# A change to a kernel

A Trainium2 kernel in raw Bass. Each change is traced through the code before it is run; then its result is given, and at the end why.

## The inputs

From the reference program:

~~~python
D_MODEL = 1024
BATCH = 1
SEQ = 512
DEPTH = 1
DEC_BATCH = 8
DEC_SEQ = 1
PAST_LEN = 2048
PAGE_SIZE = 128
MLA_HEADS = 8
D_NOPE = 128
D_ROPE = 64
D_QK = D_NOPE + D_ROPE
D_V = 128
D_LATENT = 512
ROPE_THETA = 10000.0
Q_BLOCK = 128
D_INNER = 2 * D_MODEL
SSM_HEADDIM = 64
SSM_HEADS = D_INNER // SSM_HEADDIM
SSM_GROUPS = 4
D_STATE = 128
CONV_W = 4
CONV_DIM = D_INNER + 2 * SSM_GROUPS * D_STATE
SSD_CHUNK = 128
PEER_HEADS = 8
N_KEYS = 128
N_EXPERTS = N_KEYS * N_KEYS
D_KEY = 256
PEER_TOPK = 16
TOK_BLOCK = 128
N_ADA = 6
EPS = 1e-6
IN_SPLITS = (MLA_HEADS * D_QK, D_LATENT, D_ROPE, D_INNER, CONV_DIM, SSM_HEADS, D_MODEL, D_MODEL)
IN_DIM = sum(IN_SPLITS)
IN_OFFSETS = tuple(int(v) for v in np.cumsum(IN_SPLITS)[:-1])
kernel_name = "hybrid_mla_ssd_peer_adaln_step"
~~~

The reference program's inputs, by name, type and shape:

~~~text
x_prompt: float32 [1, 512, 1024]
x_sample: float32 [8, 1, 1024]
c_prompt: float32 [1, 1024]
c_sample: float32 [8, 1024]
cache_ckv: float32 [1, 160, 128, 512]
cache_kpe: float32 [1, 160, 128, 64]
page_table: int32 [8, 16]
state_conv: float32 [1, 8, 3, 3072]
state_ssm: float32 [1, 8, 32, 64, 128]
w_ada: float32 [1, 1024, 6144]
b_ada: float32 [1, 6144]
g_mix: float32 [1, 1024]
w_in: float32 [1, 1024, 9312]
g_q: float32 [1, 192]
g_ckv: float32 [1, 512]
w_uk: float32 [1, 512, 8, 128]
w_uv: float32 [1, 512, 8, 128]
g_k: float32 [1, 192]
conv_w: float32 [1, 4, 3072]
conv_b: float32 [1, 3072]
dt_bias: float32 [1, 32]
a_log: float32 [1, 32]
d_skip: float32 [1, 32]
g_ssm: float32 [1, 2048]
w_br_a: float32 [1, 1024, 1024]
w_br_b: float32 [1, 2048, 1024]
w_out: float32 [1, 1024, 1024]
g_ffn: float32 [1, 1024]
peer_wq: float32 [1, 1024, 2048]
peer_keys1: float32 [1, 8, 128, 128]
peer_keys2: float32 [1, 8, 128, 128]
peer_u: float32 [1, 16384, 1024]
peer_v: float32 [1, 16384, 1024]
~~~

## The kernel

This version passes the check below. Parts that the changes do not touch are left out, as marked.

~~~python
from contextlib import ExitStack, contextmanager
import numpy as np
import concourse.bass as bass
from concourse import mybir
F32 = mybir.dt.float32
I32 = mybir.dt.int32
F32R = mybir.dt.float32r
U32 = mybir.dt.uint32
ALU = mybir.AluOpType
ACT = mybir.ActivationFunctionType
X = mybir.AxisListType.X
P = 128
# ... lines 13 to 15 left out
TS = 8
T = TP + TS
TT = TP // P
H = 8
NOPE, ROPE, DV, LAT = 128, 64, 128, 512
DQK = NOPE + ROPE
KL = LAT // P
PAST, PAGE = 2048, 128
NT = PAST // PAGE
DI, HD, SH, G, N = 2048, 64, 32, 4, 128
# ... lines 26 to 28 left out
CW = 4
PH, NK, DK, TK = 8, 128, 256, 16
SL = PH * TK
IN = H * DQK + LAT + ROPE + DI + CD + SH + 2 * D
EPS = 1e-6
HALF = T // 2
# ... lines 35 to 46 left out
    def sb(self, name, shape, dt=F32):
        return self.ctx.enter_context(self.nc.sbuf_tensor(f"{self.tag}_{name}", shape, dt))
# ... lines 49 to 54 left out
    before = nc.snapshot_sems()
# ... lines 56 to 82 left out
class AdaWeights:
# ... lines 84 to 92 left out
        at, n, b = self.columns[j], len(self.w), j % 2
# ... lines 94 to 108 left out
    def copy(self, act, j, ps):
# ... lines 110 to 112 left out
        act.activation(self.quarters[:, j % 2, :], ps, ACT.Copy).then_inc(self.copied, 1)
# ... lines 114 to 122 left out
def conditioned(nc, A, K, S, h_hi, h_lo, ahead, W, ps, psP, spare, held):
    with ExitStack() as ctx:
# ... lines 125 to 130 left out
        ss, ms, rms, rstd = (m.sb(n, [P, TT + 1]) for n in ("ss", "ms", "rms", "rstd"))
        mul, add = m.sb("mul", [P, KD, TS + 1]), m.sb("add", [P, KD, TS + 1])
# ... lines 133 to 145 left out
        def _(sp):
# ... lines 147 to 156 left out
            for to, of in ahead:
                sp.dma_start(to, of).then_inc(ahead_in, 16)
# ... lines 159 to 208 left out
        def _(act):
            ada.copy(act, 0, psA[:, 0, :])
            act.wait_ge(x_in, 32)
            for t, n in enumerate(tiles):
                if t:
                    act.wait_ge(summed, t)
                act.activation(squares[0:n, :], x[0:n, t, :], ACT.Square, accum_out=ss[0:n, t:t + 1]).then_inc(summed, 1)
# ... lines 216 to 219 left out
            for t, n in enumerate(tiles):
                act.activation(x[0:n, t, :], x[0:n, t, :], ACT.Copy, scale=rstd[0:n, t:t + 1]).then_inc(normed, 1)
# ... lines 222 to 225 left out
            def rounded_rows(first, end):
                for k in range(first, end):
                    act.wait_ge(h_made, k + 1)
                    act.activation(h_hi[:, k, :], xT[:, k, :], ACT.Copy).then_inc(rounded, 1)
# ... lines 230 to 232 left out
        def _(dve):
# ... lines 234 to 263 left out
            dve.tensor_scalar(ms[:, 0:TT], ss[:, 0:TT], 1.0 / D, EPS, ALU.mult, ALU.add).then_inc(meaned, 1)
            dve.tensor_scalar(ms[0:TS, TT:NT_], ss[0:TS, TT:NT_], 1.0 / D, EPS, ALU.mult, ALU.add).then_inc(meaned, 1)
            dve.wait_ge(rooted, 2)
            dve.reciprocal(rstd[:, 0:TT], rms[:, 0:TT]).then_inc(inverted, 1)
            dve.reciprocal(rstd[0:TS, TT:NT_], rms[0:TS, TT:NT_]).then_inc(inverted, 1)
# ... lines 269 to 286 left out
def lower(dve, hi, lo, x, hi_made, lo_made, value):
    dve.wait_ge(hi_made, value)
    dve.tensor_tensor(lo, x, hi.bitcast(F32), ALU.subtract).then_inc(lo_made, 1)
# ... lines 290 to 294 left out
class ProjectionWeights:
    def __init__(self, nc, n, chunks):
        self.chunks = chunks
        self.w, self.hi, self.lo = n.sb("w", [P, 2, KD, P]), n.sb("w_hi", [P, 4, KD, P], F32R), n.sb("w_lo", [P, 4, KD, P], F32R)
# ... lines 299 to 310 left out
    def round(self, pool, c):
        if c < len(self.chunks):
# ... lines 313 to 318 left out
            pool.tensor_copy(self.hi[:, c % 4], self.w[:, c % 2]).then_inc(self.rounded, 1)
# ... lines 320 to 346 left out
class AttentionInputs:
# ... lines 348 to 350 left out
        self.raw, self.sq = spaced(0), spaced(KL * T)
        self.kpeT, self.kpe_sw = n.sb("kpeT", [ROPE, T]), n.sb("kpe_sw", [ROPE, T])
# ... lines 353 to 366 left out
    def load_latents(self, sp, A, proj):
        sp.dma_start(self.raw, proj[C_CKV:C_CKV + KL].rearrange("c p t -> p c t")).then_inc(self.ckv_in, 16)
        sp.dma_start(self.g_ckv[:, :], A["g_ckv"].rearrange("l (k p) -> p (l k)", p=P), allow_slow_non_contiguous=True).then_inc(self.ckv_in, 16)
    def load_key_weights(self, sp, A, half):
        at = slice(half * KL // 2, (half + 1) * KL // 2)
        sp.dma_start(self.w_uk[:, at], A["w_uk"].rearrange("l (k p) h d -> p (l k) (h d)", p=P)[:, at]).then_inc(self.w_uk_in, 16)
    def load_rope(self, sp, A, proj):
        half = ROPE // 2
        sp.dma_start(self.kpeT[:, :], proj[C_KPE, 0:ROPE, :]).then_inc(self.rope_in, 16)
        sp.dma_start(self.kpe_sw[0:half, :], proj[C_KPE, half:ROPE, :]).then_inc(self.rope_in, 16)
        sp.dma_start(self.kpe_sw[half:ROPE, :], proj[C_KPE, 0:half, :]).then_inc(self.rope_in, 16)
        for at in (0, ROPE):
            sp.dma_start(self.cos[at:at + ROPE, :], A["rope_cos"]).then_inc(self.rope_in, 16)
            sp.dma_start(self.sin[at:at + ROPE, :], A["rope_sin"]).then_inc(self.rope_in, 16)
    def load_queries(self, sp, A, proj):
        half = ROPE // 2
        q_rows = proj.rearrange("c p t -> (c p) t")[0:H * DQK]
        heads, pairs = q_rows.rearrange("(h r) t -> r h t", h=H), q_rows.rearrange("(i e r) t -> e r i t", e=2, r=DQK)
        sp.dma_start(self.q_n[:], heads[0:NOPE]).then_inc(self.q_in, 16)
        for e in range(2):
            at = e * ROPE
            sp.dma_start(self.q_r[at:at + ROPE], pairs[e, NOPE:DQK, :, 0:TP]).then_inc(self.q_r_in, 16)
            sp.dma_start(self.q_sw[at:at + half], pairs[e, NOPE + half:DQK, :, 0:TP]).then_inc(self.q_r_in, 16)
            sp.dma_start(self.q_sw[at + half:at + ROPE], pairs[e, NOPE:NOPE + half, :, 0:TP]).then_inc(self.q_r_in, 16)
        sp.dma_start(self.w_uv, A["w_uv"].rearrange("l (k p) h d -> p (l k) (h d)", p=P)).then_inc(self.w_uv_in, 16)
    def load_samples(self, sp, A, proj):
        half = ROPE // 2
        heads = proj.rearrange("c p t -> (c p) t")[0:H * DQK].rearrange("(h r) t -> r h t", h=H)
        sp.dma_start(self.qs_r[:], heads[NOPE:DQK, :, TP:T]).then_inc(self.qs_in, 16)
        sp.dma_start(self.qs_sw[0:half], heads[NOPE + half:DQK, :, TP:T]).then_inc(self.qs_in, 16)
        sp.dma_start(self.qs_sw[half:ROPE], heads[NOPE:NOPE + half, :, TP:T]).then_inc(self.qs_in, 16)
        column = lambda ap: ap.rearrange("(p a) -> p a", a=1)
        for n, r, g in ((self.gq_n, self.gq_r, A["g_q"]), (self.gk_n, self.gk_r, A["g_k"])):
            sp.dma_start(n[:, :], column(g[0, 0:NOPE])).then_inc(self.gains_in, 16)
            for at in (0, ROPE):
                sp.dma_start(r[at:at + ROPE, :], column(g[0, NOPE:DQK])).then_inc(self.gains_in, 16)
def attention(nc, A, K, L, I, proj, oT, spare, outs, yT, g_ssm, y_sq):
    with ExitStack() as ctx:
        m = Mem(nc, ctx, "att")
        NTL = TT + 1
        ckvT = m.sb("ckvT", [P, KL, T])
        rstd = m.sb("rstd", [P, 2, HALF])
        turned_k, turned_s = m.sb("turned_k", [ROPE, T]), m.sb("turned_s", [ROPE, H, TS])
        kpe_tok, kpe_sq, kss = m.sb("kpe_tok", [P, NTL, ROPE]), m.sb("kpe_sq", [P, ROPE]), m.sb("kss", [P, NTL])
# ... lines 411 to 415 left out
        key_sq, ss, root_k, rk = m.sb("key_sq", [P, H, NOPE]), *(m.sb(k, [P, H]) for k in ("ss", "root_k", "rk"))
# ... lines 417 to 429 left out
        bank = [m.ps(f"bank{b}", [P, 512]) for b in range(8)]
# ... lines 431 to 446 left out
        def _(sp):
# ... lines 448 to 455 left out
            sp.dma_start(outs["ckv_s"][0, :, 0, :], L["ckv_new"][:, :]).then_inc(kpe_stored, 16)
# ... lines 457 to 477 left out
        def _(pe):
# ... lines 479 to 586 left out
            pe.wait_ge(latent, 1)
# ... lines 588 to 616 left out
            pe.matmul(new, I.kpeT[:, TP:T], L["q_rope"][0:ROPE, :, :].rearrange("p b h -> p (b h)"), start=False, stop=True).then_inc(new_scored, 1)
# ... lines 618 to 637 left out
        def _(act):
            def copy_weights(h):
                act.wait_ge(w_turned, h + 1)
                act.activation(w_ukT[:, h, :], bank[4 + h % 2][:, :], ACT.Copy).then_inc(w_copied, 1)
# ... lines 642 to 649 left out
            def root(t):
                n = rows(t)
                act.wait_ge(k_meaned, t + 1)
                act.activation(root_k[0:n, :], ss[0:n, :], ACT.Sqrt, scale=1.0 / DQK, bias=K["eps"][0:n, :]).then_inc(k_rooted, 1)
            def copy_values(t):
                act.wait_ge(valued, t + 1)
                act.activation(v[:, t, 0:512], bank[2][:, :], ACT.Copy)
                act.activation(v[:, t, 512:1024], bank[3][:, :], ACT.Copy).then_inc(v_copied, 1)
            def copy_latents(t):
# ... lines 659 to 662 left out
                act.activation(out, bank[7][0:rows(t), :], ACT.Copy).then_inc(c_copied, 1)
# ... lines 664 to 668 left out
            def copy_probs(h):
                for n, (b, at, w) in enumerate(((4, 0, 512), (5, 512, 512), (6, 1024, 256))):
                    act.wait_ge(p_turned, 3 * h + n + 1)
                    act.activation(probsT[:, at:at + w], bank[b][:, 0:w], ACT.Copy).then_inc(p_copied, 1)
            def keep(h):
                act.wait_ge(weighed, h + 1)
                act.activation(oT[:, h * T:h * T + TP], bank[7][:, :], ACT.Copy).then_inc(kept, 1)
# ... lines 676 to 690 left out
            act.activation(kpe_tok[:, 0:TT, :].rearrange("p t d -> p (t d)"), bank[6][:, 0:TT * ROPE], ACT.Copy).then_inc(kpe_copied, 1)
            act.activation(kpe_tok[0:TS, TT, :], bank[6][0:TS, TT * ROPE:NTL * ROPE], ACT.Copy).then_inc(kpe_copied, 1)
# ... lines 693 to 695 left out
            for t in range(NTL):
# ... lines 697 to 699 left out
                act.activation(kpe_sq[0:n, :], kpe_tok[0:n, t, :], ACT.Square, accum_out=kss[0:n, t:t + 1]).then_inc(kpe_summed, 1)
# ... lines 701 to 705 left out
            act.activation(q_sum, bank[6][:, :], ACT.Copy).then_inc(q_moved, 1)
# ... lines 707 to 731 left out
        def _(dve):
# ... lines 733 to 738 left out
            def mean(t):
# ... lines 740 to 745 left out
                dve.tensor_scalar(ss[0:n, :], ss[0:n, :], kss[0:n, t:t + 1], None, ALU.add).then_inc(k_meaned, 1)
# ... lines 747 to 768 left out
            def shares(h):
                dve.wait_ge(exped, TT * (h + 1))
                then(dve.reciprocal(share[:, :], total[:, :]))
                for q in range(TT):
                    at = slice(PACK[q], PACK[q] + (q + 1) * P)
# ... lines 774 to 776 left out
            then(dve.reciprocal(rstd[:, :, :], rstd[:, :, :]))
            for k in range(KL):
                last = dve.scalar_tensor_tensor(halves(ckvT[:, k, :]), halves(I.raw[:, k, :]), I.g_ckv[:, k:k + 1], rstd[:, :, :], ALU.mult, ALU.mult)
            last.then_inc(latent, 1)
            dve.wait_ge(I.rope_in, 112)
            for at in (0, ROPE):
                rows_ = slice(at, at + ROPE // 2)
                then(dve.tensor_scalar(I.sin[rows_, :], I.sin[rows_, :], -1.0, None, ALU.mult))
            rope(I.kpeT[:, :], I.kpe_sw[:, :], turned_k[:, :], I.cos[0:ROPE, :], I.sin[0:ROPE, :]).then_inc(k_roped, 1)
# ... lines 786 to 804 left out
            dve.scalar_tensor_tensor(L["q_rope"][0:ROPE, :, :].rearrange("p b h -> p h b"), I.qs_r[:, :, :], gg_r[0:ROPE, :], rs[0:ROPE, :, :], ALU.mult, ALU.mult)
# ... lines 806 to 814 left out
            for j in range(2):
                dve.wait_ge(s_turned, j + 1)
                for k in range(KL):
                    last = dve.tensor_copy(L["q_lat"][:, k, :, 4 * j:4 * j + 4].rearrange("p b g -> p g b"),
# ... lines 819 to 835 left out
            then(dve.tensor_tensor(L["new"][:, :, :], bank[2][0:TS, 0:TS * H].rearrange("p (b h) -> p b h", h=H),
                                   rk[0:TS, :].unsqueeze(1).to_broadcast([TS, TS, H]), ALU.mult))
            dve.tensor_tensor(L["new"][:, :, :], L["new"][:, :, :], mask[:, :, :], ALU.add).then_inc(newed, 1)
# ... lines 839 to 854 left out
def convolution(nc, A, K, S, W, FIRST, h_hi, h_lo, proj, outs, psP, ps):
    with ExitStack() as ctx:
        m = Mem(nc, ctx, "cnv")
        NB = 3
        params = m.sb("params", [P, KC, NP])
        raw, y = m.sb("raw", [P, NB, CW - 1 + T]), m.sb("y", [P, NB, T])
# ... lines 861 to 878 left out
        def _(pool):
            pool.memset(raw[:, :, 0:CW - 1], 0.0).then_inc(padded, 1)
# ... lines 881 to 892 left out
        def _(pe):
            def turn_rows(c):
# ... lines 895 to 897 left out
                pe.transpose(psR[:, c // 4 % 2, (c % 4) * P:(c % 4 + 1) * P], raw[:, c % NB, TP:], K["ident"][:, :]).then_inc(rows_turned, 1)
# ... lines 899 to 905 left out
        def _(act):
# ... lines 907 to 909 left out
            for c in range(KC + 1):
                if c < KC:
# ... lines 912 to 917 left out
                    act.activation(raw[:, s, CW - 1:].rearrange("p (s t) -> p s t", s=2), ps[:, c % 2, :, 0:HALF], ACT.Copy).then_inc(drained, 1)
                    act.wait_ge(drained, c + 1)
                    act.activation(y[:, s, 0:TP], raw[:, s, 0:TP], ACT.Identity, scale=params[:, c, NR:NR + 1],
# ... lines 921 to 926 left out
                if c and c % 4 == 0:
                    g = c // 4 - 1
                    cols = slice(g * 512, (g + 1) * 512)
# ... lines 930 to 934 left out
            act.activation(S["dt_raw"][:, :].rearrange("p (s t) -> p s t", s=2), ps[0:SH, KC % 2, :, 0:HALF], ACT.Copy).then_inc(drained, 1)
            act.activation(y[ROPE:P, 0, :].rearrange("p (s t) -> p s t", s=2), ps[ROPE:P, KC % 2, :, 0:HALF], ACT.Copy).then_inc(drained, 1)
# ... lines 937 to 939 left out
        def _(dve):
# ... lines 941 to 947 left out
            for c in range(KC):
# ... lines 949 to 951 left out
                for t in range(1, CW):
                    tap = params[:, c, NR + t:NR + t + 1]
                    dve.scalar_tensor_tensor(y[:, s, 0:TP], raw[:, s, t:t + TP], tap, y[:, s, 0:TP], ALU.mult, ALU.add)
                    held_t = params[:, c, t:NR:CW - 1] if t < CW - 1 else raw[:, s, CW - 1 + TP:]
# ... lines 956 to 967 left out
def prompt_scan(nc, A, K, S, W, FIRST, h_hi, h_lo, proj, acs_dram, outs, shared, I, ps):
# ... lines 969 to 971 left out
    with ExitStack() as ctx:
# ... lines 973 to 983 left out
        bank = [m.ps(f"bank{b}", [P, 512]) for b in range(4)]
# ... lines 985 to 1007 left out
        TOKENS, CB, Y, GROWTH, USES = 0, 5, 6, 10, 14
# ... lines 1009 to 1054 left out
        def _(pool):
            for n in range(2, GATES):
                W.round(pool, FIRST + n)
            for to, of in PAIRED[:BY_POOL]:
                pool.wait_ge(squared, max(z_order.index(to), z_order.index(of)) + 1)
                pool.tensor_tensor(z_of[to], z_of[to], z_of[of], ALU.add).then_inc(paired, 1)
            pool.wait_ge(paired, BY_POOL)
        @block.tensor
        def _(pe):
# ... lines 1064 to 1068 left out
            for c in range(TT):
                at = slice(c * P, (c + 1) * P)
# ... lines 1071 to 1084 left out
                for q in range(4):
# ... lines 1086 to 1090 left out
                    for h in range(8 * q, 8 * q + 8):
                        to = bank_of(c, Y + q)[HD * (h % 2):HD * (h % 2) + HD, (h // 2 % 4) * P:(h // 2 % 4 + 1) * P]
                        last = pe.matmul(to, x_tok[:, h * HD:(h + 1) * HD], seg[:, h, :], start=True, stop=(c == 0))
                        if c:
                            last = pe.matmul(to, state[:, h * HD:(h + 1) * HD], ce[:, h, :], start=False, stop=True)
# ... lines 1096 to 1111 left out
        def _(act):
            def drain(n):
# ... lines 1114 to 1116 left out
                act.activation(out[:, n % 2].rearrange("p (s t) -> p s t", s=2), ps_of(n)[:, :, 0:HALF], ACT.Copy).then_inc(drained, 1)
# ... lines 1118 to 1123 left out
            for c in range(TT):
                for q in range(5):
# ... lines 1126 to 1130 left out
                    act.activation(x_tok[:, q * 512:(q + 1) * 512] if q < 4 else b_tok[:, :], bank_of(c, TOKENS + q)[:, :], ACT.Copy).then_inc(copied, 1)
# ... lines 1132 to 1153 left out
            act.activation(I.sq, I.raw, ACT.Square).then_inc(I.raw_sq, 1)
# ... lines 1155 to 1157 left out
        def _(dve):
# ... lines 1159 to 1169 left out
            for c in range(TT):
                at = slice(c * P, (c + 1) * P)
# ... lines 1172 to 1230 left out
            for to, of in PAIRED[BY_POOL:]:
                dve.wait_ge(squared, max(z_order.index(to), z_order.index(of)) + 1)
                dve.tensor_tensor(z_of[to], z_of[to], z_of[of], ALU.add).then_inc(paired_last, 1)
            dve.wait_ge(paired_last, KI // 2 - BY_POOL)
        return [z_of[to] for to, _ in PAIRED]
def sample_scan(nc, A, K, S, W, FIRST, h_hi, h_lo, proj, acs_dram, outs, I, ps):
    ORDER = 9
    with ExitStack() as ctx:
# ... lines 1239 to 1249 left out
        NB = 2
# ... lines 1251 to 1275 left out
        def _(act):
# ... lines 1277 to 1282 left out
            for c, chunk in enumerate(CHUNKS):
# ... lines 1284 to 1286 left out
                act.activation(out[:, c % 2].rearrange("p (s t) -> p s t", s=2), ps_of(c)[:, :, 0:HALF], ACT.Copy if chunk < C_Z else ACT.Silu).then_inc(drained, 1)
# ... lines 1288 to 1293 left out
                if c == TURN + 3:
                    act.wait_ge(acs_stored, 16)
                    for q in range(4):
                        heads = slice(q * SH // G, (q + 1) * SH // G)
# ... lines 1298 to 1350 left out
        def _(dve):
# ... lines 1352 to 1389 left out
            for b in range(TS):
# ... lines 1391 to 1396 left out
                for g in range(G):
                    ks = slice(4 * g, 4 * g + 4)
# ... lines 1399 to 1404 left out
                for g in range(G):
                    ks = slice(4 * g, 4 * g + 4)
# ... lines 1407 to 1416 left out
def merge(nc, A, K, proj, x, x_lo, mT, parts, ada_dram):
    with ExitStack() as ctx:
# ... lines 1419 to 1451 left out
        def _(pe):
            def branch(c, outs, first, ks):
                pe.wait_ge(W.lowered, c + 1)
                for k in range(KD):
                    if c < 3:
                        pe.wait_ge(lowered, KD * c + k + 1)
                    for out, cols in outs:
                        last = products(pe, out, (W.hi[:, c % 4, k, :], W.lo[:, c % 4, k, :]), (x_hi[:, ks + k, cols], x_lo[:, ks + k, cols]),
                                        first and k == 0, not first and k == KD - 1 or ks == KI and k == KD - 1)
                last.then_inc(W.multiplied, 1)
            for d in range(KD):
                b = d % 2
                halves = [(psB[:, b, s, 0:HALF], slice(s * HALF, (s + 1) * HALF)) for s in range(2)]
                if d >= 2:
                    pe.wait_ge(used, d - 1)
                branch(3 * d, [(psA[:, b, :], slice(0, TP))], True, KI)
# ... lines 1468 to 1476 left out
        def _(act):
# ... lines 1478 to 1485 left out
            def round_x(first, end):
                for k in ORDER[first:end]:
                    act.activation(x_hi[:, k, 0:width(k)], x[:, k, 0:width(k)], ACT.Copy).then_inc(rounded, 1)
# ... lines 1489 to 1502 left out
        def _(dve):
# ... lines 1504 to 1507 left out
            def split_x(first, end):
                for n, k in enumerate(ORDER[first:end]):
                    at = slice(0, width(k))
# ... lines 1511 to 1535 left out
GS = 4
# ... lines 1537 to 1543 left out
PAGES = TS * NT
QW = H
WX = QW + H * NOPE + QW
# ... lines 1547 to 1557 left out
    s2, v, at, at_f, cand, cand2, best, j, part, part_f, hot, picked, exps, total, count = (find[k] for k in (
        "s2", "v", "at", "at_f", "cand", "cand2", "best", "j", "part", "part_f", "hot", "picked", "exps", "total", "count"))
# ... lines 1560 to 1608 left out
def experts(nc, A, K, L, parts, shared, D_, outs):
    with ExitStack() as ctx:
        m = Mem(nc, ctx, "mix")
        h2, gate2 = m.sb("h2", [P, 2, D]), m.sb("gate2", [P, D])
        ids, gate = m.sb("ids", [P, TT, SL], I32), m.sb("gate", [P, TT, SL])
        dots, coef = m.sb("dots", [P, 2, SL]), m.sb("coef", [P, 2, SL])
        sc = m.sb("sc", [P, UNITS, 2, NK])
        find = search_buffers(m)
        ss2, ms2, rms2, rstd2 = (m.sb(n, [P, TT]) for n in ("ss2", "ms2", "rms2", "rstd2"))
        ss, kss, raw = m.sb("ss", [P, 2, NT, H]), m.sb("kss", [P, 2, NT]), m.sb("raw", [P, 2, NT, H])
        rstd, s = m.sb("rstd", [P, NT, H]), m.sb("s", [P, NT + 1, 32])
        top, top_row, diag8 = m.sb("top", [P, H]), m.sb("top_row", [H, 1]), m.sb("diag8", [H, H])
# ... lines 1621 to 1626 stand in the diff
        s_s = m.sb("s_s", [P, 2, NK])
        ids_s, gate_s = m.sb("ids_s", [P, TK], I32), m.sb("gate_s", [P, TK])
        ids_half, gate_half = m.sb("ids_half", [P, EXTRA], I32), m.sb("gate_half", [P, EXTRA])
# ... lines 1630 to 1641 left out
        with ExitStack() as middle:
# ... lines 1643 to 1646 left out
            ckvT, kpeT = e.sb("ckvT", [P, 2, KL, P]), e.sb("kpeT", [2 * ROPE, 2, P])
# ... lines 1648 to 1667 left out
        keys_s = shared[:, 0:2048].rearrange("p (s h n) -> p s h n", s=2, h=PH)
        keysT_s = shared[:, 2048:4096].rearrange("p (j n) -> p j n", j=2 * PH)
# ... lines 1670 to 1675 stand in the diff
        half_normed = S("half_normed")
        gate1p_in, res_summed, x1_made, mul_made = S("gate1p_in"), S("res_summed"), S("x1_made"), S("mul_made")
# ... lines 1678 to 1684 left out
        u_in, u_used = [S(f"u_in{k}") for k in range(UR)], [S(f"u_used{k}") for k in range(UR)]
        v_in, v_used = [S(f"v_in{k}") for k in range(VR)], [S(f"v_used{k}") for k in range(VR)]
# ... lines 1687 to 1693 stand in the diff
             "lowered", "exped_p", "sums_made", "sums_spread", "shared", "weighed", "o_copied", "o_turned", "o_made"))
        (uv_in, a_in, out_in, gate1_in, scale_in, shift_in, muls_made, x1s_in, wqs_in, keyss_in, gate2s_in) = (S(n) for n in (
# ... lines 1696 to 1709 left out
        score_of = lambda unit: sc[:, unit]
        page_rows = lambda r: ckv[:, r, :] if r < NPG - SHARED else ckv_shared[:, r - (NPG - SHARED), :]
        ring = lambda g: (g + NPG - SHARED) % NPG
        rope_rows = lambda g: o_raw[:, g * ROPE:(g + 1) * ROPE] if g < SHARED else kpe[:, ring(g), :]
        rope_pair = lambda g: o_raw[:, g * ROPE:(g + 2) * ROPE] if g < SHARED else kpe[:, ring(g):ring(g) + 2, :].rearrange("p r c -> p (r c)")
        w_out_k = lambda k: (w_out_lo if k < KD // 2 else w_out_hi)[:, k % (KD // 2), :]
        wo_k = lambda k: (w_lo if k < KD // 2 else w_hi)[:, k % (KD // 2), :]
        FIRST = 3
        steps = [(h, (0,)) for h in range(FIRST)] + [(h, tuple(range(TT))) for h in range(FIRST, PH)] + [(h, tuple(range(1, TT))) for h in range(FIRST)]
        score_groups = [[[t for t in tiles if t // 2 == c] for c in range(2) if any(t // 2 == c for t in tiles)] for _, tiles in steps]
# ... lines 1720 to 1728 left out
        end = [page_slot[(q + 1) * NT - 1] + PAGE_LAG for q in range(TS)]
# ... lines 1730 to 1750 left out
        def _(sp):
# ... lines 1752 to 1792 left out
            sp.wait_ge(res_summed, 2 * TT)
            sp.dma_start(wx[:, :, QW:QW + H * NOPE], heads("w_uk")).then_inc(wx_in, 16)
            def load_page(g):
# ... lines 1796 to 1802 stand in the diff
                if n >= len(steps) - 4:
                    for g in range(2 * (n - len(steps) + 4), 2 * (n - len(steps) + 4) + 2):
                        load_page(g)
            sp.wait_ge(scored, len(steps))
            for g in range(SHARED, PAGES):
                if g >= NPG:
                    sp.wait_ge(weighed, (g - NPG) // NT + 1)
# ... lines 1810 to 1840 left out
        def _(pool):
            def hold(sem, value):
                pool.wait_ge(sem, value)
                pool.sem_inc(held, 1)
            pool.iota(find["count_i"][:, :], pattern=[[1, TK]], base=0, channel_multiplier=0).then_inc(counted, 1)
            pool.memset(s[:, :, :], 0.0).then_inc(zeroed, 1)
# ... lines 1847 to 1852 stand in the diff
                    pool.memset(q_wide[:, :, :, :], 0.0).then_inc(wide_zeroed, 1)
                if x < NSLOT + EXTRA:
                    if x % TK == 0 and x < NSLOT:
# ... lines 1856 to 1870 left out
        def _(pe):
# ... lines 1872 to 1892 left out
            def choose(n):
                tiles = steps[n][1]
                cols = slice(tiles[0] * P, (tiles[-1] + 1) * P)
# ... lines 1896 to 1898 left out
                to = bank[5 if n < FIRST else 1]
                for side in range(2):
                    last = pe.transpose(to[:, side * P:(side + 1) * P], keys[:, n % 2, side, :], K["ident"][:, :])
# ... lines 1902 to 1932 left out
            def turn(g):
# ... lines 1934 to 1939 left out
                if g % 2 == 0:
                    after(pe, rope_copied, g // 2)
                    pe.transpose(psK[:, 0:P], rope_pair(g), K["ident"][:, :]).then_inc(rope_turned, 1)
            def page_bank(g, j):
                b, odd = g // NT, g // NT % 2
                lo, hi = ((QW * odd, 392), (392, 776), (776, WX - QW * (1 - odd)))[j]
                if j == 0:
                    if g % NT == 0:
                        pe.wait_ge(q_set, b + 1)
# ... lines 1949 to 1966 stand in the diff
                pe.wait_ge(weighted_s, k // GS + 1)
                if k == 0:
# ... lines 1969 to 1981 left out
            for x in range(XEND):
# ... lines 1983 to 1993 left out
                for q in ending(x, 12):
                    pe.wait_ge(exped_p, q + 1)
                    pe.wait_ge(shared, q + 1)
                    for t in range(NT):
                        to = psO[32 * (t % 4):32 * (t % 4) + 32, :]
                        pe.matmul(to, s[:, t, :], page_rows(ring(q * NT + t)), start=(t < 4), stop=(t >= NT - 4 and t % 4 != 0), skip_group_check=True)
                    pe.matmul(psO[0:32, :], s[0:TS, NT, :], L["ckv_new"][:, :], start=False, stop=True, skip_group_check=True).then_inc(weighed, 1)
# ... lines 2001 to 2013 left out
                if TAIL <= x < TAIL + 4:
# ... lines 2015 to 2018 left out
                    for h in range(2 * (x - TAIL), 2 * (x - TAIL) + 2):
                        for k in range(KL):
                            last = pe.matmul(bank[2][:, h * TS:(h + 1) * TS], w_uv[:, k, h * DV:(h + 1) * DV], L["o_lat"][:, :, k * H + h],
# ... lines 2022 to 2024 left out
                def quarter_product(to, x_s, w, c, used):
                    for k in range(KD):
                        last = pe.matmul(to[WIDE * (k % 4):WIDE * (k % 4) + WIDE, :], x_s[:, k, :], w(k)[:, c * 512:(c + 1) * 512], start=(k < 4), stop=(k >= 4), skip_group_check=True)
                    last.then_inc(used, 1)
                def turn_quarters(to, c, done):
                    for d in range(4):
                        last = pe.matmul(to[:, d * TS:(d + 1) * TS], quarters[c][:, d * P:(d + 1) * P], sel[:, :], start=True, stop=True)
# ... lines 2032 to 2088 left out
        def _(act):
# ... lines 2090 to 2097 left out
            def keys_copy(n):
                act.wait_ge(keys_turned, n + 1)
                after(act, scored, n - 1)
                act.activation(keysT[:, n % 2].rearrange("p s n -> p (s n)"), bank[5 if n < FIRST else 1][:, 0:2 * P], ACT.Copy).then_inc(keys_copied, 1)
            def queries_copy(n):
                w = len(steps[n][1]) * P
                after(act, scored, n)
                for side in range(2):
                    act.wait_ge(q_summed, 2 * n + side + 1)
                    act.activation(qT[:, side, 0:w], bank[2 + side][:, 0:w], ACT.Copy).then_inc(q_copied, 1)
            def scores_copy(n):
# ... lines 2109 to 2112 left out
                for ts in score_groups[n]:
                    lo, c = ts[0], ts[0] // 2
                    cols = slice(lo % 2 * 2 * NK, (lo % 2 + len(ts)) * 2 * NK)
                    act.activation(score_rows[:, lo:lo + len(ts), h], bank[4 + c][:, cols].rearrange("p (t s n) -> p t s n", t=len(ts), s=2), ACT.Copy).then_inc(s_copied, 1)
            def rows_copy(t):
                for c in range(2):
                    act.wait_ge(h2_turned, 2 * t + c + 1)
                    act.activation(h2T[:, 4 * c:4 * c + 4, t * P:(t + 1) * P], bank[2 + c][:, :].rearrange("p (k n) -> p k n", k=4), ACT.Copy).then_inc(h2_copied, 1)
# ... lines 2121 to 2131 left out
            def page_copy(g):
                act.wait_ge(turned, g + 1)
                after(act, keyed, 3 * (g - 1))
                act.activation(ckvT[:, g % 2].rearrange("p k n -> p (k n)"), psT, ACT.Copy).then_inc(copied, 1)
                if g % 2 == 0:
                    act.wait_ge(rope_turned, g // 2 + 1)
                    act.activation(kpeT[:, g // 2 % 2, :], psK[:, 0:P], ACT.Copy).then_inc(rope_copied, 1)
            def page_squares(g, j):
                b, t, odd = g // NT, g % NT, g // NT % 2
                if j == 0:
                    after(act, meaned, b - 1)
                    after(act, drained, 3 * g)
                    act.activation(kpe_sq[:, :], rope_rows(g), ACT.Square, accum_out=kss[:, b % 2, t:t + 1])
                act.wait_ge(keyed, 3 * g + j + 1)
                for h in range(3 * j, min(3 * j + 3, H)):
                    at = (QW if j == 0 else 0) + (h - 3 * j) * NOPE
                    last = act.activation(psN[j][:, at:at + NOPE], psN[j][:, at:at + NOPE], ACT.Square, accum_out=ss[:, b % 2, t, h:h + 1])
                if j == 2 * odd:
                    last = act.activation(raw[:, b % 2, t, :], psN[0][:, 0:QW] if not odd else psN[2][:, 256:256 + QW], ACT.Copy)
                last.then_inc(drained, 1)
            for x in range(XEND):
                if x % GS == GS - 1 and x < NSLOT:
                    half, at = x // SL % 2, x % SL - (GS - 1)
                    act.wait_ge(u_used[x % UR], x // UR + 1)
                    act.activation(coef[:, half, at:at + GS], dots[:, half, at:at + GS], ACT.Gelu).then_inc(gelued, 1)
# ... lines 2157 to 2168 left out
                if x == 30:
                    for b in range(2):
                        act.activation(wx[:, :, 0:QW] if b == 0 else wx[:, :, WX - QW:WX], L["q_lat"][:, :, b, :], ACT.Copy).then_inc(q_set, 1)
# ... lines 2172 to 2175 left out
                if x in page_at:
# ... lines 2177 to 2179 left out
                    if g % NT == 1 and 2 <= g // NT + 1 < TS:
                        b = g // NT + 1
                        act.wait_ge(keyed, 3 * NT * (b - 1))
                        act.activation(wx[:, :, 0:QW] if b % 2 == 0 else wx[:, :, WX - QW:WX], L["q_lat"][:, :, b, :], ACT.Copy).then_inc(q_set, 1)
                for q in ending(x, 1):
                    act.wait_ge(meaned, q + 1)
                    act.activation(rstd[:, :, :], rstd[:, :, :], ACT.Sqrt, scale=1.0 / DQK, bias=K["eps"][:, :]).then_inc(rooted, 1)
# ... lines 2187 to 2189 left out
                for q in ending(x, 13):
                    act.wait_ge(weighed, q + 1)
                    act.activation(o_raw[:, :], psO, ACT.Copy).then_inc(o_copied, 1)
# ... lines 2193 to 2206 left out
                if x == TAIL + 4:
                    act.wait_ge(valued, 1)
                    act.activation(oT_s[:, :, 0:TS], bank[2][:, 0:H * TS].rearrange("p (h b) -> p h b", h=H), ACT.Copy).then_inc(oTs_copied, 1)
                for c in range(2):
                    if x == TAIL + 6 + c:
                        act.wait_ge(a_used, c + 1)
                        act.activation(quarters[c][:, :], bank[c][:, :], ACT.Copy).then_inc(a_copied, 1)
                    if x == TAIL + 12 + c:
                        act.wait_ge(out_used, c + 1)
                        act.activation(quarters[c][:, :], bank[c][:, :], ACT.Copy).then_inc(out_copied, 1)
# ... lines 2217 to 2222 left out
                if x == TAIL + 24:
                    act.wait_ge(turned_s, 1)
                    act.activation(h2T_s[:, :, 0:TS], bank[2][:, 0:KD * TS].rearrange("p (k b) -> p k b", k=KD), ACT.Copy).then_inc(h2Ts_copied, 1)
                if TAIL + 25 <= x < TAIL + 29:
                    c = x - TAIL - 25
                    act.wait_ge(keyss_turned, c + 1)
                    act.activation(keysT_s[:, 4 * c:4 * c + 4, :], bank[c % 2][:, :].rearrange("p (j n) -> p j n", j=4), ACT.Copy).then_inc(keyss_copied, 1)
                if TAIL + 26 <= x < TAIL + 30:
# ... lines 2231 to 2233 left out
                    act.activation(quarters[c % 2][:, :], bank[4 - c % 2][:, :], ACT.Copy).then_inc(wqs_copied, 1)
                if x == TAIL + 32:
                    act.wait_ge(qs_summed, 4)
                    act.wait_ge(wide_zeroed, 1)
                    for side in range(2):
                        for at in (0, PH * TS):
                            act.activation(q_wide[:, side, :, at:at + TS], bank[2][:, P:P + 2 * PH * TS].rearrange("p (h s b) -> p s h b", h=PH, s=2)[:, side], ACT.Copy).then_inc(qs_spread, 1)
                if x == TAIL + 36:
                    act.wait_ge(ss_scored, 2)
                    act.activation(s_s[:, :, :], bank[3][:, 0:2 * NK].rearrange("p (s n) -> p s n", s=2), ACT.Copy).then_inc(ss_copied, 1)
# ... lines 2244 to 2250 left out
            for c in range(2):
                cols = slice(c * 512, (c + 1) * 512)
# ... lines 2253 to 2257 left out
        def _(dve):
# ... lines 2259 to 2262 left out
            dve.tensor_copy(newpad[0:TS, :, :], L["new"][:, :, :])
# ... lines 2264 to 2273 left out
            def norm(t):
                to = h2[:, t, :] if t < 2 else xt[t % 2]
# ... lines 2276 to 2280 left out
                then(dve.scalar_tensor_tensor(to, xt[t % 2], rstd2[:, t:t + 1], mul2, ALU.mult, ALU.mult))
                dve.tensor_tensor(to, to, add2, ALU.add).then_inc(normed, 1)
            dve.wait_ge(gate1p_in, 16)
            dve.wait_ge(x_in[0], 16)
            for c in range(2):
                cols = slice(c * 512, (c + 1) * 512)
# ... lines 2287 to 2296 left out
            for c in range(2):
                cols = slice(c * 512, (c + 1) * 512)
# ... lines 2299 to 2332 left out
            for x in range(XEND):
# ... lines 2334 to 2337 left out
                        residual(t)
                    if x == NORM_AT[t]:
                        norm(t)
# ... lines 2341 to 2346 stand in the diff
                    after(dve, weighed, q)
                    dve.tensor_tensor(s[:, 0:NT, 0:H], raw[:, q % 2], rstd[:, :, :], ALU.mult)
                    then(dve.tensor_copy(s[:, NT, 0:H], newpad[:, q, :]))
                    dve.tensor_reduce(top[:, :], s[:, :, 0:H].rearrange("p t h -> p h t"), X, ALU.max).then_inc(topped, 1)
                for q in ending(x, 6):
                    dve.wait_ge(top_turned, q + 1)
                    then(dve.tensor_reduce(top_row[:, :], psO[0:H, 0:P], X, ALU.max))
                    dve.tensor_scalar(diag8[:, :], K["ident"][0:H, 0:H], top_row[:, :], None, ALU.mult).then_inc(diag8_made, 1)
                for q in ending(x, 8):
                    dve.wait_ge(top_spread, q + 1)
                    dve.tensor_tensor(s[:, :, 0:H], s[:, :, 0:H], psO[:, 128:128 + H].unsqueeze(1).to_broadcast([P, NT + 1, H]), ALU.subtract).then_inc(lowered, 1)
# ... lines 2358 to 2363 left out
                for q in ending(x, 19):
                    dve.wait_ge(o_turned, q + 1)
                    dve.wait_ge(shared, q + 1)
                    dve.tensor_tensor(L["o_lat"][:, q, :].rearrange("p (k h) -> p k h", h=H), psO[:, 0:KL * H].rearrange("p (k h) -> p k h", h=H),
# ... lines 2368 to 2406 left out
                if x == SAMPLE_SEARCH + PARTS // 2:
                    dve.wait_ge(found, PARTS * (UNITS + 1))
                    for lo, hi, cols in ((0, P // 2, slice(0, EXTRA)), (P // 2, P, slice(EXTRA, TK))):
                        dve.tensor_copy(ids_half[lo:hi, :], ids_s[lo:hi, cols]).then_inc(halved, 1)
                        then(dve.tensor_copy(gate_half[lo:hi, :], gate_s[lo:hi, cols]))
# ... lines 2412 to 2423 left out
                if x >= GS + 1 and (x - GS - 1) % GS == 0:
                    g = (x - GS - 1) // GS
                    half, at = g * GS // SL % 2, g * GS % SL
                    if g < NSLOT // GS:
# ... lines 2428 to 2430 left out
                        dve.tensor_tensor(coef[:, half, at:at + GS], coef[:, half, at:at + GS], gate[:, g * GS // SL, at:at + GS], ALU.mult).then_inc(weighted, 1)
# ... lines 2432 to 2445 left out
            for c in range(2):
                cols = slice(c * 512, (c + 1) * 512)
# ... lines 2448 to 2450 left out
def step(nc, A, outs, D_):
    with ExitStack() as whole:
# ... lines 2453 to 2455 left out
        L = {"q_lat": m.sb("q_lat", [P, KL, TS, H]), "q_rope": m.sb("q_rope", [2 * ROPE, TS, H]), "new": m.sb("new", [TS, TS, H]),
# ... lines 2457 to 2459 left out
        with ExitStack() as front:
# ... lines 2461 to 2496 left out
            with ExitStack() as part:
                part.enter_context(own_semaphores(nc))
                Mem(nc, part, "mla").sb("place", [P, INPUTS_PLACE])
                attention(nc, A, K, L, I, D_["proj"], oT, S["x"][:, KI:KC, :], outs, S["x"][:, 0:KI, :], S["g_ssm"], y_sq)
            merge(nc, A, K, D_["proj"], S["x"], x_lo, shared[:, :].rearrange("p (k t) -> p k t", k=KD), parts, D_["ada"])
        with ExitStack() as part:
            part.enter_context(own_semaphores(nc))
            experts(nc, A, K, L, parts, shared, D_, outs)
def copies(nc, tag, pairs, name):
    with ExitStack() as ctx:
# ... lines 2507 to 2509 left out
        def _(sp):
            for to, of in pairs:
                sp.dma_start(to, of).then_inc(done, 16)
            sp.wait_ge(done, 16 * len(pairs))
def store(nc, tag, pairs):
    copies(nc, tag, [(to, of[:]) for to, of in pairs], "stored")
def load(nc, tag, pairs):
    copies(nc, tag, [(to[:], of) for to, of in pairs], "loaded")
# ... lines 2518 to 2523 left out
def rope_tables():
    half = ROPE // 2
    pos = np.concatenate([np.arange(TP), np.full(TS, PAST)]).astype(np.float32)
    inv = (10000.0 ** (-np.arange(half) / half)).astype(np.float32)
# ... lines 2528 to 2551 left out
~~~

## The check

Each version is built for the chip and then run in the instruction-level simulator with its race detector on. The run must end, and the outputs must be finite and agree with the reference within bounds. A version can fail by a data race, a semaphore race, a deadlock, NaN or inf, wrong values, a read of memory that it has not written, or a refusal by the build. The simulator fills memory that was never written with NaN and refuses most reads of bytes that still belong to an earlier tile. The race detector takes semaphore waits and drains, with what follows from them, as order. Queue order serves between TensorE's matmuls and transposes, except in the row-tile case below; on another engine it does not order a compute instruction's write after an earlier compute instruction's read, whatever the distance. It also counts as data races, when nothing orders them, two engines on one PSUM bank and 32-partition quadrant, reads included; two matmuls from different row tiles of one tiling mode into one bank and quadrant; and two Pool instructions in which different Q7 cores both read or both write the same 16 partitions, the cores being counted from each operand's start partition. A wait on an engine's compute instruction covers its earlier compute instructions. Most reads of SBUF or PSUM bytes last written under another tensor's name are refused, padding included.

## Change 1, to the kernel above

~~~diff
--- before.py
+++ after.py
@@ -1621,6 +1621,7 @@
         part_sum, share, o_raw = m.sb("part_sum", [P, H]), m.sb("share", [P, H]), m.sb("o_raw", [P, LAT])
         newpad, sel, kpe_sq = m.sb("newpad", [P, TS, H]), m.sb("sel", [P, H]), m.sb("kpe_sq", [P, ROPE])
         table = m.sb("table", [1, PAGES], I32)
+        q_pair = m.sb("q_pair", [2 * ROPE, TS, 2, H])
         mine, mineT = m.sb("mine", [P, TS]), m.sb("mineT", [TS, P // TS, TS])
         oT_s, mT_s, h2T_s = m.sb("oT_s", [P, H, WIDE]), m.sb("mT_s", [P, KD, WIDE]), m.sb("h2T_s", [P, KD, WIDE])
         ss_s, ms_s, rms_s, rstd_s = (m.sb(n, [TS, 1]) for n in ("ss_s", "ms_s", "rms_s", "rstd_s"))
@@ -1670,6 +1671,7 @@
         pair = [m.ps(f"pair{b}", [P, 2, 512]) for b in range(4)]
         bank = [pair[b // 2][:, b % 2, :] for b in range(8)]
         psT, psK, psN, psO = bank[0], bank[1], (bank[2], bank[3], bank[4]), bank[5]
+        rope_of = lambda b: psK[:, P + b % 2 * NT * H:P + (b % 2 + 1) * NT * H].rearrange("p (t h) -> p t h", t=NT)
         acc = pair[3][:, :, :].rearrange("p c n -> p (c n)")
         S = m.sem
         x_in, x1_stored, wo_in = [S(f"x_in{t}") for t in range(TT)], [S(f"x1_stored{b}") for b in range(2)], [S(f"wo_in{j}") for j in range(4)]
@@ -1687,7 +1689,7 @@
         gelued, weighted, x1b_in, y_made, y_stored, h2_in, held = (S(n) for n in (
             "gelued", "weighted", "x1b_in", "y_made", "y_stored", "h2_in", "held"))
         page_in = [S(f"page_in{r}") for r in range(NPG // 4)]
-        rope_turned, rope_copied, rope_spread = S("rope_turned"), S("rope_copied"), S("rope_spread")
+        rope_turned, rope_copied, rope_spread, pair_zeroed, roped = (S(n) for n in ("rope_turned", "rope_copied", "rope_spread", "pair_zeroed", "roped"))
         (turned, copied, keyed, drained, q_set, meaned, rooted, topped, top_turned, diag8_made, top_spread, lowered, exped_p,
          sums_made, sums_spread, shared, weighed, o_copied, o_turned, o_made) = (S(n) for n in (
              "turned", "copied", "keyed", "drained", "q_set", "meaned", "rooted", "topped", "top_turned", "diag8_made", "top_spread",
@@ -1796,7 +1798,9 @@
                 page = sp.value_load(table[0:1, g:g + 1], min_val=0, max_val=A["cache_ckv"].shape[1] - 1)
                 sp.dma_start(page_rows(ring(g)), A["cache_ckv"][0, bass.ds(page, 1)].rearrange("a p c -> (a p) c")).then_inc(page_in[ring(g) // 4], 16)
                 sp.dma_start(rope_rows(g), A["cache_kpe"][0, bass.ds(page, 1)].rearrange("a p c -> (a p) c")).then_inc(page_in[ring(g) // 4], 16)
-            sp.dma_start(L["q_rope"][ROPE:2 * ROPE], L["q_rope"][0:ROPE]).then_inc(rope_spread, 16)
+            sp.wait_ge(pair_zeroed, 1)
+            for b in range(2):
+                sp.dma_start(q_pair[b * ROPE:(b + 1) * ROPE, :, b, :], L["q_rope"][0:ROPE]).then_inc(rope_spread, 16)
             sp.wait_ge(table_in, 16)
             for n in range(5, len(steps)):
                 query_weights(n)
@@ -1847,6 +1851,7 @@
             pool.memset(newpad[:, :, :], NEG).then_inc(zeroed, 1)
             for tile in (oT_s, mT_s, h2T_s):
                 pool.memset(tile[:, :, :], 0.0).then_inc(zeroed, 1)
+            pool.memset(q_pair[:, :, :, :], 0.0).then_inc(pair_zeroed, 1)
             for x in range(NSLOT + EXTRA + BEHIND):
                 if x == TAIL + 8:
                     hold(weighed, TS)
@@ -1949,18 +1954,19 @@
                     if g == 0:
                         pe.wait_ge(wx_in, 16)
                         pe.wait_ge(s_copied, scores_before[-1])
-                        pe.wait_ge(rope_spread, 16)
                     pe.wait_ge(copied, g + 1)
-                    pe.wait_ge(rope_copied, g // 2 + 1)
                 after(pe, drained, 3 * (g - 1) + j + 1)
                 to = psN[j][:, QW * odd * (j == 0):QW * odd * (j == 0) + hi - lo]
                 for k in range(KL):
                     last = pe.matmul(to, ckvT[:, g % 2, k, :], wx[:, k, lo:hi], start=(k == 0), stop=(k == KL - 1))
-                    if k == 0 and j == 2 * odd:
-                        half = slice(ROPE * (g % 2), ROPE * (g % 2) + ROPE)
-                        pe.matmul(psN[0][:, 0:QW] if not odd else psN[2][:, 256:256 + QW], kpeT[half, g // 2 % 2, :], L["q_rope"][half, b, :],
-                                  start=False, stop=False)
                 last.then_inc(keyed, 1)
+                if j == 1 and g % 2 == 0:
+                    t = g % NT
+                    if g == 0:
+                        pe.wait_ge(rope_spread, 32)
+                    pe.wait_ge(rope_copied, g // 2 + 1)
+                    pe.matmul(rope_of(b)[:, t:t + 2, :].rearrange("p t h -> p (t h)"), kpeT[:, g // 2 % 2, :], q_pair[:, b, :, :].rearrange("p e h -> p (e h)"),
+                              start=True, stop=True).then_inc(roped, 1)
             def expert_row(k):
                 x = NSLOT + k
                 pe.wait_ge(v_in[x % VR], 16 * (x // VR + 1))
@@ -2341,6 +2347,8 @@
                 for q in ending(x, 0):
                     dve.wait_ge(drained, 3 * NT * (q + 1))
                     dve.tensor_tensor(rstd[:, :, :], ss[:, q % 2], kss[:, q % 2].unsqueeze(2).to_broadcast([P, NT, H]), ALU.add).then_inc(meaned, 1)
+                    dve.wait_ge(roped, NT // 2 * (q + 1))
+                    then(dve.tensor_tensor(raw[:, q % 2], raw[:, q % 2], rope_of(q), ALU.add))
                 for q in ending(x, 3):
                     dve.wait_ge(rooted, q + 1)
                     then(dve.reciprocal(rstd[:, :, :], rstd[:, :, :]))
~~~

### Trace

1. The hunks, in order.
- New SBUF tile `q_pair` [128, 8, 2, 8] fp32, 512 bytes per partition.
- `rope_of(b)`: a view of `psK` (bank 1), columns 128 + 128·(b%2) onward, 128 wide.
- New semaphores `pair_zeroed` and `roped`.
- SP: the copy inside `L["q_rope"]` becomes a wait on `pair_zeroed` and two DMAs into `q_pair`; `rope_spread` now counts to 32.
- Pool: `memset` of `q_pair`, incrementing `pair_zeroed`.
- PE `page_bank`: the waits on `rope_spread` and `rope_copied` leave j == 0; the rope matmul into `psN` goes; a new matmul into `rope_of(b)` follows j == 1 for even g and increments `roped`.
- DVE `ending(x, 0)`: waits on `roped`, adds `rope_of(q)` from PSUM into `raw[:, q % 2]`.

2. Is `q_pair` written before it is read? The memset covers all bytes under that name, SP waits `pair_zeroed` ≥ 1, the two DMAs write partitions 0–63 at e = 0 and 64–127 at e = 1, which are disjoint, and PE waits `rope_spread` ≥ 32, the full count of both. The source `L["q_rope"][0:ROPE]` is the half that `attention` writes, as before. The runs are 8 elements of 32 bytes, contiguous in the last dim. The chain memset, DMA, matmul is closed.

3. Shapes and values. For page pair (g, g+1), `kpeT[:, g // 2 % 2, :]` holds page g's rope rows on partitions 0–63 and page g+1's on 64–127. The moving operand `q_pair[:, b]` is [128, 16]; column (0, h) is non-zero on rows 0–63 only, column (1, h) on rows 64–127 only. The output is therefore page g's scores at t and page g+1's at t+1. Columns: g = 0 writes 128–143, g = 14 writes 240–255, g = 16 (b = 1) writes 256–271, g = 126 (b = 7, t = 14) writes 368–383. All lie inside the 512 columns of bank 1 and clear of `psK[:, 0:P]`. Each matmul has `start=True, stop=True`; the Trainium skill, page "PSUM — Partial Sum Buffer", states that such a matmul clears bits and leaves other data in place, so earlier pairs survive. The arithmetic matches the removed accumulation.

4. Counts. `roped` rises once per even g: 8 per sample, 64 in all. DVE waits `NT // 2 * (q + 1)` = 8, 16, …, 64. The last value is reached. `rope_copied` ≥ g // 2 + 1 is raised by `page_copy(g)`, which also raises `copied`, already needed at j == 0. No new wait is unreachable.

5. What leaves with the moved wait? `rope_copied` at j == 0 guarded the read of `kpeT`; it now stands directly before the new read. Overwrite of `kpeT[:, g // 2 % 2]` happens in `page_copy(g + 4)`, behind `after(act, keyed, 3 * (g + 3))`. That count is raised by the j = 2 matmul of page g + 2, later on PE than the rope matmul of g, and a wait on an engine's compute instruction covers its earlier compute instructions. Closed by that line.

6. Does ACT's read of bank 1 meet the new matmul? `page_copy(g')` reads `psK[:, 0:P]` for even g'. For g' = g the matmul waits `rope_copied` ≥ g // 2 + 1, so it comes after. For g' = g + 2, ACT waits `after(act, keyed, 3 * (g + 1))`; page g raises `keyed` to 3g+1, 3g+2, 3g+3 at j = 0, 1, 2. The value 3g+3 comes from j = 2 of page g, which follows the rope matmul placed after j = 1. With g = 0: the wait is `keyed` ≥ 3, and the rope matmul stands between increments 2 and 3. This explains the choice of j == 1, and PE against ACT is ordered. The earlier use of bank 1 by `keys_copy` ends before scoring, which `s_copied` at g == 0 covers.

7. Does DVE's new read of bank 1 meet another engine? The read `rope_of(q)` spans all 128 partitions, so all four quadrants of bank 1. The check counts two engines on one bank and quadrant as a race, reads included; the same PSUM page reports that disjoint columns of one bank still collide. The b % 2 halves separate addresses only.
Before the read stand `drained` ≥ 48(q+1) and `roped` ≥ 8(q+1). For q = 0: `drained` ≥ 48 is `page_squares(15, 2)`, `roped` ≥ 8 is the matmul of g = 14. The read increments no semaphore that PE or ACT waits on; `meaned` is incremented by the instruction before it.
Accesses to bank 1 around it: `pe.transpose(psK[:, 0:P], rope_pair(g), …)` for g = 16, 18, …; ACT's copy of `psK[:, 0:P]` for the same g; the rope matmuls g = 16, 18, … into columns 256 onward.
The rope matmul of g = 16 follows `after(pe, drained, 3 * 15 + 1 + 1)`, `drained` ≥ 47, plus `q_set` ≥ 2 and `rope_copied` ≥ 9, all raised by ACT. The one for g = 18 needs `drained` ≥ 53 and `rope_copied` ≥ 10. Neither is covered by `roped` ≥ 8, which lies before them, nor by `drained` ≥ 48, whose `keyed` wait reaches only 48. In the other direction a DVE increment would have to reach PE. ACT's `after(act, meaned, b - 1)` for b = 1 asks for nothing, and `meaned` ≥ 1 precedes the read in any case. The first later DVE increment is `topped` at `ending(x, 3)`, three slots on, consumed by PE at a later slot. The lines that map pages to slots are left out. The printed `end[q] = page_slot[...] + PAGE_LAG`, the two-deep `ss`, `kss`, `raw` and the halves of `rope_of` show pages of sample q+1 running while sample q ends. The rope matmul of g = 16 is after DVE's gates and carries no DVE wait of its own, so PE's write and DVE's read of bank 1 stand unordered. The same holds for q = 1 to 6; only q = 7 has no following pages.

8. The write into `raw[:, q % 2]`. ACT's copy into it is covered by `drained` ≥ 48(q+1). ACT rewrites that half for b = q + 2 behind `meaned` ≥ q + 1, raised before the new add; the passing read of `raw` at `ending(x, 3)` is later still, and `rooted` and `topped` traffic lies between. This is a lesser suspicion and arises a sample later than step 7. The reuse of `rope_of` columns by b = q + 2 likewise comes later.

9. Legality. The DVE add has one PSUM input and one SBUF input, fp32, shapes [128, 16, 8] on both. The matmul uses all 128 rows from partition 0. The memset is on SBUF. Growth is 512 bytes and two semaphores; the totals cannot be formed from the printed lines.

10. Weighing. Values, counts and initialisation hold (steps 2 to 6). Step 7 leaves DVE reading bank 1 at the end of sample 0 while PE's transposes and rope matmuls and ACT's copies for sample 1 use that bank with no wait tying them. The detector judges by order, so this should be reported on any schedule, at q = 0. The forecast is a data race as a PSUM bank conflict on `psK`.

Verdict before the run: it fails with a data race (chance of passing: 7 in 100).

### Result

The version failed with a data race.

~~~text
PsumBankConflict: PSUM bank conflict (core 0): DVE READ(mix_pair0) and the earlier PE WRITE(mix_pair0) both use PSUM bank 1, partitions 0-31, and nothing orders them: the earlier instruction is PE instruction #6265 and engine DVE is only synchronized with PE instructions through #6247.
Prior Instruction I-19001 :  PE Matmult wait:S[mix_rope_copied]>=9 out=[dt.float32@mix_pair0_set+512:[[1024, 128], [1, 128]]] in=[dt.float32@all_ident_set:[[128, 128], [1, 128]], dt.float32@pag_kpe_set+640:[[1536, 128], [1, 128]]] start_tensor_calc=True stop_tensor_calc=True is_transpose=True tile_size=(128, 128) tile_position=(0, 0)  update:S[mix_rope_turned]++1
Current Instruction I-26229 : DVE TensorTensor wait:S[mix_roped]>=8 out=[dt.float32@mix_raw_set:[[256, 128], [1, 128]]] in=[dt.float32@mix_raw_set:[[256, 128], [1, 128]], dt.float32@mix_pair0_set+640:[[1024, 128], [1, 128]]] op=AluOpType.add  update:S[mix_chain]++1
~~~

## Trying a fix

Step 7 found this fault. PE #6265 is its transpose for page 16, the one that waits `mix_rope_copied` ≥ 9. The DVE add waits `mix_roped` ≥ 8 and knows PE only through #6247. A repair must keep DVE out of bank 1: ACT, already ordered there, can drain each page pair.

~~~diff
--- before.py
+++ after.py
@@ -1945,4 +1945,5 @@
                 if g % 2 == 0:
                     after(pe, rope_copied, g // 2)
+                    after(pe, drained, 3 * (g - 1))
                     pe.transpose(psK[:, 0:P], rope_pair(g), K["ident"][:, :]).then_inc(rope_turned, 1)
             def page_bank(g, j):
@@ -2150,4 +2151,7 @@
                     act.activation(kpe_sq[:, :], rope_rows(g), ACT.Square, accum_out=kss[:, b % 2, t:t + 1])
                 act.wait_ge(keyed, 3 * g + j + 1)
+                if j == 2 and g % 2 == 0:
+                    act.wait_ge(roped, g // 2 + 1)
+                    act.activation(s_s[:, b % 2, t * H:(t + 2) * H], rope_of(b)[:, t:t + 2, :].rearrange("p t h -> p (t h)"), ACT.Copy)
                 for h in range(3 * j, min(3 * j + 3, H)):
                     at = (QW if j == 0 else 0) + (h - 3 * j) * NOPE
@@ -2347,7 +2351,6 @@
                 for q in ending(x, 0):
                     dve.wait_ge(drained, 3 * NT * (q + 1))
+                    then(dve.tensor_tensor(raw[:, q % 2], raw[:, q % 2], s_s[:, q % 2, :].rearrange("p (t h) -> p t h", t=NT), ALU.add))
                     dve.tensor_tensor(rstd[:, :, :], ss[:, q % 2], kss[:, q % 2].unsqueeze(2).to_broadcast([P, NT, H]), ALU.add).then_inc(meaned, 1)
-                    dve.wait_ge(roped, NT // 2 * (q + 1))
-                    then(dve.tensor_tensor(raw[:, q % 2], raw[:, q % 2], rope_of(q), ALU.add))
                 for q in ending(x, 3):
                     dve.wait_ge(rooted, q + 1)
~~~

ACT's drain precedes `drained` 3g+3, which PE awaits before the next transpose, so bank 1 stays ordered. `drained` 48(q+1) covers the drain for DVE, and the add now precedes `meaned`, which gates reuse of both halves. `s_s` holds exactly two samples of 128 scores and costs no space. The risks are a left-out earlier use of `s_s` and an emission order in which the new PE wait closes a cycle; #6265 following page 15's last bank makes that unlikely. Chance of passing: 83 in 100.

The patched version deadlocked.

~~~text
DeadlockException: Deadlock detected!
simulate(): machine quiescent with 25 timeline(s) still parked — deadlock:
  Core 0: PE waits for ACT, ACT waits for PE.
  Core 0: PE is stuck at I-18618 (Matmult, kernel.py:1948): mix_drained (Sem190) is 2 and must be >= 3. ACT I-22417 (Activation, kernel.py:2158) would add 1, but comes 5 instructions after I-22410, where ACT is stuck; 381 more instructions would add to it.
  Core 0: ACT is stuck at I-22410 (Activation, kernel.py:2142): mix_keyed (Sem189) is 2 and must be >= 3. PE I-18622 (Matmult, kernel.py:1962) would add 1, but comes 4 instructions after I-18618, where PE is stuck; 381 more instructions would add to it.
  Core 0: SP is stuck at I-10527 (Tenso
~~~

### A second try, on top of the first

The bank conflict is not reported again, but the first patch fell short: its wait closes a cycle. Its text also misread the page: `rope_copied` ≥ 9 belongs to page 18. PE's I-18618 is page 2's transpose, awaiting `drained` ≥ 3. ACT adds that at I-22417 in `page_squares(0, 2)`, behind I-22410, which fits `page_copy(2)` needing `keyed` ≥ 3. PE raises that at I-18622, four instructions after its own wait. So `turn(g + 2)` stands before `page_bank(g, 2)`, while both counts at 2 show `page_bank(0, 1)` and `page_squares(0, 1)` finished. The rope matmul directly follows `page_bank(g, 1)`'s increment. The drain can therefore move to j == 1, and the transpose then await only `drained` 3 * (g - 2) + 2. The SP line is cut.

~~~diff
--- before.py
+++ after.py
@@ -1945,5 +1945,5 @@
                 if g % 2 == 0:
                     after(pe, rope_copied, g // 2)
-                    after(pe, drained, 3 * (g - 1))
+                    after(pe, drained, 3 * (g - 2) + 2)
                     pe.transpose(psK[:, 0:P], rope_pair(g), K["ident"][:, :]).then_inc(rope_turned, 1)
             def page_bank(g, j):
@@ -2151,5 +2151,5 @@
                     act.activation(kpe_sq[:, :], rope_rows(g), ACT.Square, accum_out=kss[:, b % 2, t:t + 1])
                 act.wait_ge(keyed, 3 * g + j + 1)
-                if j == 2 and g % 2 == 0:
+                if j == 1 and g % 2 == 0:
                     act.wait_ge(roped, g // 2 + 1)
                     act.activation(s_s[:, b % 2, t * H:(t + 2) * H], rope_of(b)[:, t:t + 2, :].rearrange("p t h -> p (t h)"), ACT.Copy)
~~~

For page 2 the wait becomes `drained` ≥ 2, a count the stalled run had reached. ACT's drain now also awaits `roped`, raised on PE before that transpose, so no cycle shows there. The transpose follows the drain on bank 1, and `drained` 48(q+1) still covers DVE's add. Left-out slot order at sample boundaries could close another cycle, and an unprinted use of `s_s` could conflict; both seem less likely than a pass. Chance of passing: 84 in 100.

The patched version passed the check.

The pass bears out both edits: the lower `drained` count ends the cycle, and with the drain at `j == 1` bank 1 stays ordered; a chip was not tried. This cures the fault. ACT takes on a copy per page pair, `meaned` now follows the add, and from page 2 on the transpose also awaits ACT's drain of the page pair before it; these edits were not tested alone. The first try's "A repair must keep DVE out of bank 1" is too strict: a DVE increment after the add, awaited by PE before its next access to the bank, would also order the two, if that wait closes no cycle. Both tries guessed at left-out emission order, the first wrongly. "So `turn(g + 2)` stands before `page_bank(g, 2)`" is shown for page 2.

## Why change 1 failed

The deciding rule, from the check and the Trainium skill, page "PSUM — Partial Sum Buffer", is order by bank and quadrant. Before the change no printed DVE line touched `psK`; `rope_turned` and `rope_copied` ordered PE against ACT. The DVE read that the change adds has no wait in either direction against PE's transpose for page 18. For the deadlock: the awaited increment must not itself stand behind the waiter.

By that page a chip is harmed whenever the two accesses overlap: `PSUM_COLLISION`, status 1004, and wrong data for the reader (not run).

The trace in hindsight. The forecast was right, and step 7 decided it. It listed the transposes but singled out the rope matmul of g = 16; the message names a transpose. One sentence of step 7 is false: "The first later DVE increment is `topped`"; `then(dve.reciprocal(rstd...))` precedes it, and the message shows a `then` line updating `mix_chain`. Step 10's "with no wait tying them" is too wide if page 2's order holds at page 16: the transpose and ACT copy of page 16 then come before `drained` 48, which DVE awaits. Step 7's overlap of samples rested on left-out slot lines; the result confirms it for q = 0, while the failing order at q = 1 to 6 is not run. Step 6's `keys_copy` remark and step 8 also rested on left-out lines; the patched version puts the add ahead of `meaned`, which settles the new add of step 8 but not the later read of `raw`.

To carry over. When a change gives an engine a new access to a PSUM bank, even to spare columns, list every other engine's access to that bank and quadrant and find an order in one direction for each pair, from waits, drains and what follows from them. Alternating column ranges inside one bank orders nothing. Before adding such a wait, check on both engines that its increment does not stand behind the waiter.
